# A change to a kernel

A Trainium2 kernel in raw Bass. Each change is traced through the code before it is run; then its result is given, and at the end why.

## The inputs

From the reference program:

~~~python
D_MODEL = 1024
BATCH = 1
SEQ = 256
DEPTH = 2
N_EVEN = (DEPTH + 1) // 2
N_ODD = DEPTH // 2
A_WIDTH = D_MODEL // 2
A_GROUP = 128
A_GROUPS = A_WIDTH // A_GROUP
A_CHUNK = 128
LN_EPS = 1e-5
B_WIDTH = D_MODEL // 2
B_HEAD = 64
B_HEADS = B_WIDTH // B_HEAD
LORA_W = 64
LORA_A = 64
LORA_G = 128
GN_EPS = 64e-5
SHIFT_W = 3 * B_WIDTH + LORA_W + LORA_A + LORA_G
EVEN_IN = 2 * A_WIDTH + SHIFT_W
C_HEAD = 64
C_HEADS = D_MODEL // C_HEAD
C_PATTERNS = ((128, 1), (512, 4), (2048, 16))
Q_BLOCK = 128
NEG_INF = -1e30
D_FF = 2816
CONV_WIDTH = 3
RMS_EPS = 1e-6
N_EVEN_2 = (DEPTH + 1) // 2
N_ODD_2 = DEPTH // 2
N_SUB = 3
FFN_RES = 0.5
D_FF_2 = ((8 * D_MODEL // 3 + 127) // 128) * 128
POOL_WINDOWS = (2, 4, 8, 16)
POOL_GROUPS = len(POOL_WINDOWS)
POOL_DIM = D_MODEL // 2
POOL_GROUP_DIM = POOL_DIM // POOL_GROUPS
D_SSM = D_MODEL
SSD_HEADDIM = 64
SSD_HEADS = D_SSM // SSD_HEADDIM
SSD_GROUPS = 2
D_STATE = 128
CONV_K = 4
CONV_DIM = D_SSM + 2 * SSD_GROUPS * D_STATE
def setup_inputs(seed=0):
    out = dict(first_inputs(seed))
    for name, value in second_inputs(seed + 1).items():
        if name != "x":
            out[name + "_2"] = value
    for name, value in third_inputs(seed + 2).items():
        if name != "x":
            out[name + "_3"] = value
    return out
def setup_inputs(seed=0):
    import zlib
    import numpy as np
    out = dict(_drawn_inputs(seed))
    spreads = {}
    factors = {'ev_ln_g': 5.213,
     'ev_ln_b': 4.75,
     'ev_b_s': 3.521,
     'ev_w2': 6.523,
     'ev_a0': 2.914,
     'ev_k_k': 8.0,
     'ev_k_a': 6.025,
     'ev_gn_g': 6.441,
     'ev_gn_b': 5.47,
     'od_norm': 8.0,
     'pool_scale_2': 5.388,
     'ssd_conv_b_2': 6.823,
     'ssd_d_2': 6.97,
     'ssd_norm_g_2': 3.486,
     'mla_q_norm_g_2': 8.0,
     'mla_kv_norm_g_2': 7.605,
     'gla_out_norm_3': 3.205,
     'conv_b_3': 4.033}
    for name, (base, spread) in spreads.items():
        noise = np.random.default_rng([zlib.crc32(name.encode()), seed]).standard_normal(out[name].shape)
        drawn = base * np.exp(spread * noise) if base else spread * noise
        out[name] = jnp.asarray(drawn.astype(out[name].dtype))
    for name, factor in factors.items():
        out[name] = (out[name] * factor).astype(out[name].dtype)
    return out
~~~

## The kernel

This version passes the check below. Parts that the changes do not touch are left out, as marked.

~~~python
from contextlib import ExitStack
import numpy as np
import concourse.bass as bass
from concourse import mybir
F32 = mybir.dt.float32
F32R = mybir.dt.float32r
I32 = mybir.dt.int32
ALU = mybir.AluOpType
ACT = mybir.ActivationFunctionType
P = 128
T = 256
NCH = T // P
D = 1024
KD = D // P
# ... lines 15 to 18 left out
SLOTS = 3
# ... lines 20 to 29 left out
BASE = {}
UNITS = 0
for _n, _k, _c in STREAM:
    BASE[_n] = UNITS
# ... lines 34 to 114 left out
def three_blocks(nc, dram, out, counts):
    S = Steps(counts)
    stack = ExitStack()
    with stack:
# ... lines 119 to 126 left out
        hf = sb("hf", [P, KD, T])
# ... lines 128 to 170 left out
        h_hi = sb("h_hi", [P, KD, T], F32R)
        h_lo = sb("h_lo", [P, KD, T], F32R)
# ... lines 173 to 185 left out
        def after(name):
            return steps[name.split(":")[0]], S.at(name)
        def step(name):
            S.mark(name)
            return steps[name.split(":")[0]], 1
# ... lines 191 to 208 left out
        ones, ident, blk64, tri = C("ones"), C("ident"), C("blk64"), C("tri", 256)
# ... lines 210 to 226 left out
        def lo(dve, n, i=0):
            if not isinstance(i, int) or n < UNITS:
                dve.wait_ge(hi_ready, n + 1 + i * 3)
                dve.tensor_tensor(w_lo[:, n % SLOTS], ring[:, n % SLOTS], w_hi[:, n % SLOTS],
                                  ALU.subtract).then_inc(lo_ready[n % SLOTS], 1)
# ... lines 232 to 241 left out
        def unit_by_kind(pe, n):
# ... lines 243 to 257 left out
            for k in range(KD):
                if n == 0 and k % 2 == 0:
                    pe.wait_ge(*after(f"dve:ev.lo{k // 2}"))
# ... lines 261 to 278 left out
        def a_unit(pe, n, bank, i=0, blocks=2, ks=KD, parts=None, mid=None):
            pe.wait_ge(lo_ready[n % SLOTS], n // SLOTS + 1 + i)
            s = n % SLOTS
            if parts:
# ... lines 283 to 289 left out
                for k in range(ks):
                    if k % 2 == 0:
                        pe.wait_ge(*after(f"dve:{parts}.lo{k // 2}"))
# ... lines 293 to 344 left out
        def norm_act_squares(act, tag, src, kb, eps, ready, dst=0):
            for q, (k, n) in enumerate(square_tiles(tag, kb)):
                for w in ready(q):
                    act.wait_ge(*w)
                act.activation(hf[:, dst + k:dst + k + n], src[:, k:k + n], ACT.Square).then_inc(*step(f"act:{tag}.sq{q}"))
# ... lines 350 to 383 left out
        def keep_warm(pe, n, bank=1, tag=None):
            for _ in range(n):
                if tag == "ev":
                    pe.matmul(ps[bank][:, 0:T], once[:, 0:P], once[:], start=True, stop=True)
                else:
                    pe.matmul(ps[bank][:, 0:T], ones, tri, start=True, stop=True)
# ... lines 390 to 442 left out
        def norm_pe_over(pe, tag):
            over = norm_banks(tag)[1]
            pe.wait_ge(*after(f"dve:{tag}.rstd"))
            for c in range(NCH):
                done = pe.matmul(ps[over][:, c * P:(c + 1) * P], rtok[:, c:c + 1].broadcast_to([P, P]), ident,
# ... lines 448 to 460 left out
        def twice_tables(dve):
            ones_at = twice_w[:].rearrange("p a k b -> p (a k) b")[:, :, 0]
            dve.tensor_copy(ones_at, ones[:, 0:2 * KD])
            for w, name in enumerate(TWICE.values()):
# ... lines 465 to 476 left out
        def norm_dve_parts(dve, tag, src, kb, gain, shift=None, dst=0, split=True, to=None):
            dve.wait_ge(*after(f"pe:{tag}.over"))
            rstd_over = ps[norm_banks(tag)[1]][:, 0:T]
            for k in range(kb):
                dve.scalar_tensor_tensor(out=hf[:, dst + k] if to is None else to[:, k], in0=src[:, k],
                                         scalar=gain(k), in1=rstd_over, op0=ALU.mult,
                                         op1=ALU.mult).then_inc(*step(f"dve:{tag}.h{k}"))
            for q in range(kb // 2 if split else 0):
                dve.wait_ge(*after(f"act:{tag}.hi{2 * q + 1}"))
                k = dst + 2 * q
                if shift is None:
                    done = dve.tensor_tensor(h_lo[:, k:k + 2], hf[:, k:k + 2], h_hi[:, k:k + 2], ALU.subtract)
                else:
                    for j in range(2):
                        done = dve.scalar_tensor_tensor(out=h_lo[:, k + j], in0=hf[:, k + j], scalar=shift(k + j),
                                                        in1=h_hi[:, k + j], op0=ALU.add, op1=ALU.subtract)
                done.then_inc(*step(f"dve:{tag}.lo{q}"))
        DOWN_BANKS = {"dil": (2, 3, 0, 1), "mla": (2, 3, 0, 1)}
        def residual_dve(dve, tag, last_unit, factor=None, between=None):
            if tag in TWICE:
                dve.wait_ge(*after(f"dve:{tag}.re7"))
            for q, (k, n) in enumerate(square_tiles(tag, KD)):
# ... lines 499 to 516 left out
        def b_stage_pe(pe, name, waits, tag, shift=0, begin=0):
            for l in range(begin, count[name]):
# ... lines 519 to 522 left out
                b_unit(pe, BASE[name] + l, 0, lambda kk: e_hi[:, 2 * l + kk - KD] if far else h_hi[:, (2 * l + kk + shift) % KD],
                       lambda kk: e_lo[:, 2 * l + kk - KD] if far else h_lo[:, (2 * l + kk + shift) % KD],
# ... lines 525 to 531 left out
        def b_stage_dve(dve, name, owed=0):
            for l in range(count[name] - owed):
                lo(dve, BASE[name] + l + SLOTS)
# ... lines 535 to 583 left out
        def a_stage_dve(dve, name, ch=None, behind={}):
            groups(dve, name, 0, ch or count[name], lambda n, i: lo(dve, n + SLOTS, i))
            for l in range(ch or count[name], count[name]):
                lo(dve, BASE[name] + l + SLOTS)
# ... lines 588 to 593 left out
        MOD_TURN = {name: [FFN_TURNS * q, FFN_TURNS * max(q - 2, 0)] for q, name in enumerate(MOD_FIRST)}
# ... lines 595 to 686 left out
        def ffn_dve(dve, name):
            f = int(name[3:])
            conv = name in conv_ffns
            def up(m, n, i):
# ... lines 691 to 706 left out
                if m % 2 == 0:
                    lo(dve, n + SLOTS, i)
# ... lines 709 to 715 left out
                if m % 2 == 1 and m < KF - 1:
                    lo(dve, n + SLOTS, i)
                if name in dve_alone:
                    dve.wait_ge(ghi_done, 22 * f + m + 1 + i * 2)
                    dst, src = (g_lo[:, m], g_hi[:, m]) if isinstance(i, int) else (g_lo[:, m + 2 * i], g_hi[:, m + 2 * i])
                    dve.tensor_tensor(dst, gf[:, e], src, ALU.subtract).then_inc(glo_done, 1)
# ... lines 722 to 728 left out
            def down(j, n, i):
                if name in dve_alone and j < 9:
                    lo(dve, n + SLOTS, i)
# ... lines 732 to 738 left out
        def ffn_pool(pool, name):
            f = int(name[3:])
            def up(m, n, i):
                pool.wait_ge(ghi_done, 22 * f + m + 1 + i * 2)
                dst, src = (g_lo[:, m], g_hi[:, m]) if isinstance(i, int) else (g_lo[:, m + 2 * i], g_hi[:, m + 2 * i])
                pool.tensor_tensor(dst, gf[:, m % 2], src, ALU.subtract).then_inc(glo_done, 1)
            def down(j, n, i):
                if j < 9:
                    lo(pool, n + SLOTS, i)
            ffn_order(pool, name, up, down)
        def ffn_pool_owed(pool, n):
            if n < UNITS:
                pool.wait_ge(lo_ready[(n - 1) % SLOTS], (n - 1) // SLOTS + 1)
                lo(pool, n)
        EB, EW = 5632, 9216
        ev_raw = carve(0, 22, T)
# ... lines 755 to 760 stand in the diff
        ev_vtok = carve(EW + 2048, NCH, 512)
        ev_ws = carve(EW + 3072, 4, P)
        ev_ya = carve(EW + 6656, 4, T)
        ev_w2a2 = carve(EW + 4608, 512)
# ... lines 765 to 772 left out
        ev_ar = carve(EW, 4, NCH, 2, P)
        ev_be = carve(EW + 2048, 4, NCH, P)
# ... lines 775 to 777 left out
        ev_bonus = carve(EW + 10752, 4, T)
        ev_m4 = [carve(EW + 6656, 8, 4, P), carve(5120, 8, 4, P)]
        ev_xq, ev_xo, ev_ltc = carve(1024, 16, 2, 64), carve(3072, 16, 64), carve(4096, 16, 64)
        ev_mt = [carve(EW + 6144, 4, 64), carve(EW + 11776, 4, 64)]
        ev_y = hf[:, 0:4].rearrange("p a b -> p (a b)").rearrange("p (m t) -> p m t", m=16)
        halves = [slice(0, 64), slice(64, P)]
# ... lines 784 to 793 left out
        ev_pair, ev_pairT, ev_ident = ev_lc[:, 0:64], ev_lc[:, 384:448], ev_lc[:, 448:512]
        ev_lev = ev_lc[:, 64:384].rearrange("p (l t) -> p l t", l=5)
        tri2 = tri.rearrange("p (e t) -> p e t", e=2)
        omka = sb("omka", [P, 4])
        omu = sb("omu", [P, 14])
        def bank(i, *shape):
            names = "abcde"[:len(shape)]
            return ps[i][:, 0:int(np.prod(shape))].rearrange(
                f"p ({' '.join(names)}) -> p {' '.join(names)}", **dict(zip(names[1:], shape[1:])))
        def by_block(ap, nb):
            return ap.unsqueeze(1).broadcast_to([P, nb, ap.shape[-1]])
        def by_token(ap, n):
            return ap.unsqueeze(len(ap.shape)).broadcast_to([*ap.shape, n])
        def ev_act_loads(act):
            s = load_sem("ev")
# ... lines 809 to 813 left out
            act.dma_start(gb_hot[0:33], dram["c_gla"][0:33, 0:384]).then_inc(load_sem("rel"), 16)
            act.dma_start(gb_rel[0:32], dram["rel_bias"]).then_inc(load_sem("rel"), 16)
            act.dma_start(gb_rel[32:33], dram["const"][0:1, CCOL["ones"]:CCOL["ones"] + 8]).then_inc(load_sem("rel"), 16)
            act.dma_start(ev_rows[0:1], dram["ev_rows"].rearrange("(a p) n -> a p n", a=1)).then_inc(s, 16)
# ... lines 818 to 828 stand in the diff
                                       ALU.mult).then_inc(*step(f"pool:ev.mt{n}"))
            for g in range(4):
                if g == 0:
                    pool.wait_ge(*after("pool:ev.mt19"))
                pool.wait_ge(*after(f"dve:ev.xx5_{g}"))
                copied = pool.tensor_copy(ev_xo[64:P, 4 * g:4 * g + 4], ev_xq[64:P, 4 * g:4 * g + 4, 1])
            copied.then_inc(*step("pool:ev.xo"))
        def ev_pe_early(pe):
            raw, pm = ev_raw, ev_pm
# ... lines 838 to 840 left out
            for l in range(2, EV_UNITS):
                if l == 3:
                    pe.wait_ge(z_free, zbase["ev_in"] + 2)
# ... lines 844 to 851 left out
                if l == 6:
                    pe.wait_ge(load_sem("ev"), 96)
                    pe.wait_ge(*after("act:ev.lora"))
                    pe.wait_ge(*after("dve:ev.xc"))
                    for c in range(NCH):
                        pe.matmul(ps[3 + c][:], pm[0:64, 12, c * P:(c + 1) * P], ev_w2a2[0:64], start=True, stop=False)
                        for b in (2 * c, 2 * c + 1):
                            done = pe.matmul(bank(5 + b // 2, 2, T)[:, b % 2], ev_w2a2[64:128, b * P:(b + 1) * P],
                                             pm[64:128, 12], start=True, stop=True)
# ... lines 861 to 875 left out
                if l == 10:
                    pe.wait_ge(*after("dve:ev.kkm"))
                    for b in range(4):
                        for c in range(NCH):
                            for e in range(2):
                                d = b * P + 64 * e
# ... lines 882 to 897 stand in the diff
            for b in range(4):
# ... lines 899 to 909 stand in the diff
                pe.matmul(ps[3 + c][:], ones[0:1], ev_rows[0:1, 1], start=True, stop=False, skip_group_check=True)
            for c in range(NCH):
                for g in range(4):
# ... lines 913 to 918 stand in the diff
            pe.wait_ge(*after("act:ev.g"))
            pe.wait_ge(*after("dve:ev.p11"))
            for c in range(NCH):
# ... lines 922 to 927 stand in the diff
                for b in range(4):
                    done = pe.transpose(bank((5, 2)[j], 4, P)[:, b], src[:, b, 0], ident)
# ... lines 930 to 959 stand in the diff
                    done = pe.matmul(ps[6][64 * e:64 * e + 64, 64 * h:64 * h + 64], ev_m4[0][:, h, 1, 64 * e:64 * e + 64],
                                     ev_v[:, 0, 64 * h:64 * h + 64], start=h == 0, stop=h == 7, skip_group_check=True)
            done.then_inc(*step("pe:ev.r0"))
            for h in range(0, 8, 2):
                for e in range(2):
                    pe.matmul(bank(7, 4, 64)[64 * e:64 * e + 64, h // 2], ev_m4[1][:, h, 1, 64 * e:64 * e + 64],
                              ev_v[:, 1, 64 * h:64 * h + 64], start=h == 0, stop=False, skip_group_check=True)
            pe.wait_ge(*after("act:ev.bk"))
            for l in range(6):
                for g in range(4):
# ... lines 970 to 975 left out
                    for q in range(4):
                        m, o = 4 * g + q, bank(n % 2, 8, 64)
                        if l == 5:
                            done = pe.matmul(o[64:P, q], ev_m4[g // 2][0:64, g % 2 + 2 * q, 3, 64:P], ev_xq[0:64, m, 0],
                                             start=True, stop=True)
                            continue
                        for e in halves:
                            done = pe.matmul(o[e, q], ev_mt[g % 2][e, q], ev_xq[e, m, 0], start=True, stop=True)
# ... lines 984 to 992 left out
            pe.wait_ge(*after("dve:ev.yalo"))
# ... lines 994 to 996 left out
            for h in range(1, 8, 2):
                for e in range(2):
                    pe.matmul(bank(6, 4, 64)[64 * e:64 * e + 64, h // 2], ev_m4[1][:, h, 1, 64 * e:64 * e + 64],
# ... lines 1000 to 1009 left out
            for h in range(8):
                r = ev_rows_of(h)
                done = pe.matmul(bank(7 - h % 2, 4, 64)[:, h // 2], ev_ar[r, h // 2, 1, 1], ev_z[r, h // 2], start=False,
# ... lines 1013 to 1020 left out
            for h in range(8):
                r = ev_rows_of(h)
                pe.matmul(bank(7, 4, P)[r, h // 2], ev_z[r, h // 2], ev_ar[r, h // 2, 1, 0], start=h < 2, stop=False,
# ... lines 1024 to 1030 left out
            for b in range(4):
                done = pe.matmul(bank(6 + b // 2, 2, T)[:, b % 2], blk64, ev_o[:, b], start=True, stop=True)
            done.then_inc(*step("pe:ev.om"))
            ev_out_part(pe, 1, 0, 7)
            pe.wait_ge(*after("act:ev.osq"))
            head_sums(pe, "ev.o", ps[0])
            ev_out_part(pe, 1, 7, 10)
# ... lines 1038 to 1043 stand in the diff
            for h in range(8):
                m, o = 8 * c + 4 * (h % 2) + h // 2, ps[c][:, 64 * h:64 * h + 64]
                pe.matmul(o[0:64], ev_xq[0:64, m, 1], ev_r[0:64, h], start=True, stop=True)
                done = pe.matmul(o[64:P], ev_xo[:, m], ev_r[:, h], start=True, stop=True)
            done.then_inc(*step(f"pe:ev.u{c}"))
        def ev_pe_values(pe, c, at, first):
            for h in range(8):
                pe.matmul(bank(at, 4, P)[ev_rows_of(h), h // 2], ev_v[:, c, 64 * h:64 * h + 64], ev_m4[c][:, h, 0],
                          start=first and h < 2, stop=False, skip_group_check=True)
        def ev_pe_corrections(pe, c, at):
            for h in range(8):
                done = pe.matmul(bank(at, 4, P)[ev_rows_of(h), h // 2], ev_u[:, h], ev_m4[c][:, h, 2], start=False, stop=h > 5,
                                 skip_group_check=True)
            done.then_inc(*step(f"pe:ev.o{c}"))
        def ev_out_part(pe, l, first, end):
# ... lines 1059 to 1062 left out
            for kk, b in [(i // 8, i % 8) for i in range(first, end)]:
                c = (8 * kk + b) * P
                done = product(pe, down_block(b, False), (w_hi[:, s, c:c + P], w_lo[:, s, c:c + P]), h_hi[:, 2 * l + kk],
                               h_lo[:, 2 * l + kk], l == 0 and kk == 0 and b % 2 == 0, False, skip_group_check=True)
            if end == 16:
                done.then_inc(unit_done, 1)
        def head_sums(pe, tag, sums):
            for b in range(4):
                done = token_sums(pe, sums, b, lambda c: slice(8 * c + 2 * b, 8 * c + 2 * b + 2), blk64[:, 0:P:64],
                                  NCH, True)
            done.then_inc(*step(f"pe:{tag}ss"))
        def head_over(pe, tag, first):
            pe.wait_ge(*after(f"dve:{tag}rs"))
            for c in range(NCH):
                for h in range(8):
                    done = pe.matmul(bank(first + h // 4, 2, T)[64 * (h % 2):64 * (h % 2) + 64, h // 2 % 2, c * P:(c + 1) * P],
                                     hroot[:, 1, 8 * c + h:8 * c + h + 1].broadcast_to([P, 64]), ident,
                                     start=True, stop=True)
            done.then_inc(*step(f"pe:{tag}over"))
# ... lines 1082 to 1090 stand in the diff
                    done = pe.matmul(o[0:64, q, 1], ev_y[64:P, m], ev_xq[64:P, m, 1], start=True, stop=True)
                    continue
                for e in halves:
                    pe.matmul(o[e, q, 0], ev_xq[e, m, 1], ev_y[e, m], start=True, stop=True)
                for e in halves:
                    done = pe.matmul(o[e, q, 1], ev_y[e, m], ev_xq[e, m, 1], start=True, stop=True)
            done.then_inc(*step(f"pe:ev.xx{l}_{g}"))
        def ev_act_early(act):
            raw, pm = ev_raw, ev_pm
            for l in range(EV_UNITS):
                n = BASE["ev_in"] + l
# ... lines 1102 to 1104 left out
                if 3 <= l < 10:
                    act.wait_ge(z_free, zbase["ev_in"] + l)
                    for b in ORDER[2 * l - 6:2 * l - 4]:
                        act.activation(pm[:, b], raw[:, raw_of[b]], ACT.Copy, scale=omu[:, b:b + 1]).then_inc(*step(f"act:ev.p{b}"))
                if l == 3:
                    act.wait_ge(*after("dve:ev.xc"))
                    act.activation(ev_sq, ev_xc, ACT.Square).then_inc(*step("act:ev.sq"))
                if l == 4:
                    act.wait_ge(*after("dve:ev.p13"))
                    act.activation(pm[0:64, 12], pm[0:64, 12], ACT.Tanh)
                    act.activation(pm[:, 13], pm[:, 13], ACT.Sigmoid).then_inc(*step("act:ev.lora"))
# ... lines 1116 to 1119 left out
                if l == 6:
                    act.wait_ge(*after("dve:ev.kk0"))
                    act.wait_ge(unit_done, BASE["ev_in"] + 1)
                    act.activation(hf[:, 0:4], ev_kk, ACT.Square).then_inc(*step("act:ev.kksq"))
# ... lines 1124 to 1131 left out
                if l == 8:
# ... lines 1133 to 1142 left out
                    done.then_inc(*step("act:ev.e2"))
                if l == 10:
                    act.wait_ge(*after("pe:ev.f"))
                    act.activation(ev_f, ps[7][:, 0:4], ACT.Exp, scale=-HALF_E).then_inc(*step("act:ev.f"))
                    act.wait_ge(*after("pe:ev.vT"))
# ... lines 1148 to 1150 left out
        def ev_act(act):
            raw, pm = ev_raw, ev_pm
# ... lines 1153 to 1159 left out
            act.dma_start(skew, gb_row[0:8].unsqueeze(1).broadcast_to([8, P, 384])).then_inc(load_sem("skew"), 16)
# ... lines 1161 to 1164 left out
            act.wait_ge(*after("dve:ev.ya"))
            act.activation(h_hi[:, 0:4], ev_ya, ACT.Copy).then_inc(*step("act:ev.yahi"))
            act.wait_ge(*after("pe:ev.bk"))
            for j in range(2):
                done = act.activation(ev_bk[:, j], ps[(5, 2)[j]][:], ACT.Copy)
# ... lines 1170 to 1176 stand in the diff
                    act.wait_ge(*after(f"pe:ev.y{n}"))
                    if l == 0 and g == 0:
                        act.wait_ge(*after("pe:ev.bonus"))
                        act.wait_ge(*after("dve:ev.kk"))
                    if l > 0:
                        act.wait_ge(*after(f"pe:ev.xx{l - 1}_{g}"))
                    r = slice(0 if l < 5 else 64, P)
# ... lines 1184 to 1186 left out
            act.activation(hf[:, 0:4], ev_oc, ACT.Square).then_inc(*step("act:ev.osq"))
# ... lines 1188 to 1190 left out
            for j in range(2):
                act.wait_ge(*after(f"dve:ev.yb{j}"))
                act.activation(h_hi[:, 4 + 2 * j:6 + 2 * j], ev_yb[:, 2 * j:2 * j + 2],
                               ACT.Copy).then_inc(*step(f"act:ev.ybhi{j}"))
# ... lines 1195 to 1201 stand in the diff
                                             op0=ALU.mult, op1=ALU.add).then_inc(*step("dve:ev.xc"))
                if 3 <= l < 10:
                    for b in ORDER[2 * l - 6:2 * l - 4]:
                        dve.wait_ge(*after(f"act:ev.p{b}"))
                        dve.scalar_tensor_tensor(out=pm[:, b, 1:T], in0=raw[:, raw_of[b], 0:T - 1], scalar=V("ev_mu", b),
                                                 in1=pm[:, b, 1:T], op0=ALU.mult, op1=ALU.add).then_inc(*step(f"dve:ev.p{b}"))
                if l == 5:
                    dve.wait_ge(*after("dve:ev.p7"))
                    for b in range(4):
                        done = dve.tensor_scalar(ev_kk[:, b], pm[:, 4 + b], V("ev_k_k", b), None, ALU.mult)
# ... lines 1212 to 1215 left out
                    dve.tensor_tensor(ev_xc, ev_xc, by_block(rstd[:], 4), ALU.mult).then_inc(*step("dve:ev.v1"))
                if l == 6:
                    dve.wait_ge(*after("dve:ev.v1"))
                    for b in range(4):
                        done = dve.tensor_scalar(ev_xc[:, b], ev_xc[:, b], V("ev_ln_g", b), V("ev_ln_b", b), ALU.mult, ALU.add)
                    done.then_inc(*step("dve:ev.vn"))
                if l == 7:
                    dve.wait_ge(*after("act:ev.a"))
                    for b in range(4):
                        done = dve.tensor_scalar(hf[:, 4 + b], ev_a[:, b], V("ev_k_a", b), omka[:, b:b + 1], ALU.mult, ALU.add)
                    done.then_inc(*step("dve:ev.ka1"))
                    dve.wait_ge(*after("dve:ev.ka1"))
                    dve.tensor_tensor(pm[:, 4:8], pm[:, 4:8], hf[:, 4:8], ALU.mult).then_inc(*step("dve:ev.k"))
                if l == 8:
# ... lines 1230 to 1233 left out
                    for b in range(4):
                        done = dve.scalar_tensor_tensor(out=hf[:, 4 + b], in0=pm[:, b], scalar=V("ev_r_k", b),
                                                        in1=pm[:, 4 + b], op0=ALU.mult, op1=ALU.mult)
                    done.then_inc(*step("dve:ev.rk"))
                    dve.wait_ge(*after("act:ev.kkr"))
                    dve.reciprocal(hroot[:, 1], hroot[:, 0]).then_inc(*step("dve:ev.krs"))
                if l == 10:
# ... lines 1241 to 1247 left out
                    dve.wait_ge(*after("pe:ev.vT"))
                    r4 = pm[:, 0:4].rearrange("p b (c t) -> p b c t", c=2)
                    dve.tensor_tensor(ev_ar[:, :, :, 0], r4, ev_e1[:, :, :, 0], ALU.mult)
                    dve.tensor_tensor(ev_ar[:, :, :, 1], ev_kk.rearrange("p b (c t) -> p b c t", c=2), ev_e1[:, :, :, 1],
                                      ALU.mult).then_inc(*step("dve:ev.ar"))
        def ev_dve_solved(dve, c):
            dve.wait_ge(*after(f"pe:ev.u{c}"))
            dve.tensor_scalar(ev_u.rearrange("p h v -> p (h v)"), ps[c][:], -1.0, None, ALU.mult).then_inc(*step(f"dve:ev.u{c}"))
        def ev_dve(dve):
# ... lines 1257 to 1311 stand in the diff
                if l == 3:
                    for b in range(4):
                        done = dve.tensor_scalar(ev_bonus[:, b], ev_bonus[:, b], V("ev_gn_b", b), None, ALU.add)
                    done.then_inc(*step("dve:ev.shift"))
# ... lines 1316 to 1335 left out
            for j in range(2):
                s = slice(2 * j, 2 * j + 2)
# ... lines 1338 to 1344 left out
                dve.tensor_tensor(ev_oc[:, s], ev_oc[:, s], ev_bonus[:, s], ALU.add).then_inc(*step(f"dve:ev.ob{j}"))
                dve.wait_ge(*after(f"dve:ev.ob{j}"))
                dve.tensor_tensor(ev_yb[:, s], ev_oc[:, s], ev_g[:, s], ALU.mult).then_inc(*step(f"dve:ev.yb{j}"))
            for j in range(2):
                dve.wait_ge(*after(f"act:ev.ybhi{j}"))
                dve.tensor_tensor(h_lo[:, 4 + 2 * j:6 + 2 * j], ev_yb[:, 2 * j:2 * j + 2], h_hi[:, 4 + 2 * j:6 + 2 * j],
                                  ALU.subtract).then_inc(*step(f"dve:ev.yblo{j}"))
# ... lines 1352 to 1408 left out
        def att_pe_step(pe, a, k):
            t, n = a["tag"], a["heads"] // 2
            if k < n:
# ... lines 1412 to 1416 left out
                for j in range(last + 1):
                    for c in range(NCH):
                        for e, h in enumerate(pair):
# ... lines 1420 to 1424 left out
            if m >= 0:
                pe.wait_ge(*after(f"act:{t}.pt{m}"))
                if m % 2 == 0 and m >= 4:
                    pe.wait_ge(*after(f"dve:{t}.lo{m // 2 - 2}"))
# ... lines 1429 to 1436 left out
            if 0 <= m < n:
# ... lines 1438 to 1440 left out
                for e in range(2):
                    for j in range(3):
                        done = pe.transpose(ps[4 + e][:, j * P:(j + 1) * P],
                                            a["s"][:, (2 * m + e) % 6, j * P:(j + 1) * P], ident)
# ... lines 1445 to 1475 left out
        def att_dve_step(dve, a, k, between=None):
# ... lines 1477 to 1493 left out
            if 0 <= m < n:
                pair = slice(2 * m, 2 * m + 2)
# ... lines 1496 to 1504 left out
            if m >= 0 and m % 2 == 1:
                j = m // 2
                dve.wait_ge(*after(f"act:{t}.hi{j}"))
                dve.tensor_tensor(a["to"][1][:, 2 * j:2 * j + 2], bank(6 + j % 2, 2, T), a["to"][0][:, 2 * j:2 * j + 2],
                                  ALU.subtract).then_inc(*step(f"dve:{t}.lo{j}"))
        def att_rows(a, h, c):
            return a["s"][:, h % 6, 0:P] if c == 0 else a["s"][:, h % 6, P:3 * P]
        def att_parts(a):
            return [f"dve:{a['tag']}.lo{j}" for j in range(a["heads"] // 4)]
# ... lines 1514 to 1531 left out
        def dil_pe(pe):
# ... lines 1533 to 1540 left out
            for l, (what, _) in enumerate(DIL_ORDER):
# ... lines 1542 to 1550 left out
            for l in range(4):
                if l < 3:
                    att(12 + l)
                pe.wait_ge(*after(f"dve:dil.att.lo{l}"))
# ... lines 1555 to 1558 left out
        def dil_act(act):
            b = BASE["qkv"]
            act.dma_start(dl_bias, dram["c_dil"]).then_inc(load_sem("dil"), 16)
            for l, (what, j) in enumerate(DIL_ORDER):
# ... lines 1563 to 1579 left out
        def dil_dve(dve):
            b = BASE["qkv"]
            for l in range(16):
                low = (lambda l=l: lo(dve, b + l + 2)) if 1 <= l <= 14 else None
# ... lines 1584 to 1615 left out
        def mla_pe(pe):
# ... lines 1617 to 1668 left out
            for l in range(4):
# ... lines 1670 to 1674 left out
                pe.wait_ge(*after(f"dve:mla.att.lo{l}"))
                b_unit(pe, BASE["mla_o"] + l, 0, lambda kk: n_hi[:, 2 * l + kk], lambda kk: n_lo[:, 2 * l + kk], l == 0, l == 3,
                       "mla" if l == 3 else None, banks=DOWN_BANKS["mla"], mid=(lambda: att(ML_HEAD[16])) if l == 2 else None)
        def mla_act(act):
# ... lines 1679 to 1681 left out
            def squares(tag, j, dst):
                act.wait_ge(z_free, z + (1 if tag == "mla.kv" else 2 + j))
                src = ml_kv_in if tag == "mla.kv" else ml_q_in[:, 2 * j:2 * j + 2]
                act.activation(hf[:, dst:dst + 2], src, ACT.Square).then_inc(*step(f"act:{tag}.sq{j}"))
            def halves():
                for k in range(2):
                    act.wait_ge(*after(f"dve:mla.kv.h{k}"))
                    act.activation(e_hi[:, k], hf[:, 6 + k], ACT.Copy).then_inc(*step(f"act:mla.kv.hi{k}"))
# ... lines 1690 to 1737 left out
        def mla_dve(dve):
# ... lines 1739 to 1748 left out
            dve.tensor_tensor(e_lo[:, 0:2], hf[:, 6:8], e_hi[:, 0:2], ALU.subtract).then_inc(*step("dve:mla.kv.lo0"))
# ... lines 1750 to 1757 left out
            dve.tensor_scalar(ml_turn, ml_turn, MAGIC, None, ALU.subtract).then_inc(*step("dve:mla.t1"))
# ... lines 1759 to 1818 left out
        def ssd_pool(pool):
# ... lines 1820 to 1834 left out
            pool.tensor_tensor(sd_pd, sd_pd, sd_u, ALU.subtract).then_inc(*step("pool:ssd.d"))
            for j in range(3):
                s = slice(2 * j, 2 * j + 2)
                pool.wait_ge(*after(f"dve:ssd.yz{j}"))
                pool.tensor_tensor(hf[:, s], sd_y[:, s], sd_y[:, s], ALU.mult).then_inc(*step(f"pool:ssd.gsq{j}"))
                if j == 1:
                    pool.wait_ge(*after("pool:ssd.gsq1"))
                    pool.tensor_tensor(hf[:, 0:2], hf[:, 0:2], hf[:, 2:4], ALU.add).then_inc(*step("pool:ssd.gs0"))
                if j == 2:
                    pool.wait_ge(*after("pool:ssd.gsq2"))
                    pool.tensor_tensor(hf[:, 4], hf[:, 4], hf[:, 5], ALU.add).then_inc(*step("pool:ssd.gs1"))
# ... lines 1846 to 1982 left out
        def ssd_act(act):
# ... lines 1984 to 2052 left out
            act.activation(hf[:, 6:8], sd_y[:, 6:8], ACT.Square).then_inc(*step("act:ssd.gsq3"))
# ... lines 2054 to 2063 left out
        def ssd_dve(dve):
# ... lines 2065 to 2151 left out
            def low(j):
# ... lines 2153 to 2155 left out
                dve.tensor_tensor(lo_, hf[:, 2 * j:2 * j + 2], hi_, ALU.subtract).then_inc(*step(f"dve:ssd.ylo{j}"))
# ... lines 2157 to 2188 left out
        def gla_pool(pool):
            for h in range(4):
                pool.wait_ge(*after(f"act:gla.gsq{h}"))
                pool.tensor_tensor(hf[:, 2 * h], hf[:, 2 * h], hf[:, 2 * h + 1], ALU.add).then_inc(*step(f"pool:gla.gpair{h}"))
        def gla_pe(pe):
# ... lines 2194 to 2276 left out
            for l in range(2):
                pe.wait_ge(*after(f"dve:gla.att.lo{1 - l}"))
# ... lines 2279 to 2281 left out
        def gla_act(act):
# ... lines 2283 to 2319 left out
            def squares():
                act.activation(root[:, 2:3], eps_at[1e-6], ACT.Sqrt)
                for h in range(4):
                    act.wait_ge(*after(f"pe:gla.o{h}"))
                    act.activation(hf[:, 2 * h:2 * h + 2], bank(2 + h, 2, T), ACT.Square).then_inc(*step(f"act:gla.gsq{h}"))
# ... lines 2325 to 2357 left out
        def gla_dve(dve):
# ... lines 2359 to 2399 left out
            def low():
                for h in range(4):
                    s = slice(2 * h, 2 * h + 2)
                    dve.wait_ge(*after(f"act:gla.ghi{h}"))
                    dve.tensor_tensor(p_lo[:, s], gl_r[:, s], p_hi[:, s], ALU.subtract).then_inc(*step(f"dve:gla.glo{h}"))
# ... lines 2405 to 2422 left out
            def last_low(q):
                s, p = slice(2 * q, 2 * q + 2), (2 * q + 4) % KD
                dve.wait_ge(*after(f"act:gla.mhi{q}"))
                dve.tensor_tensor(h_lo[:, p:p + 2], gl_mixed[:, s], h_hi[:, p:p + 2], ALU.subtract).then_inc(*step(f"dve:gla.mlo{q}"))
# ... lines 2427 to 2440 left out
        with nc.Block() as block:
            @block.sync
            def _(sp):
# ... lines 2444 to 2497 left out
                for q in range(4):
                    sp.wait_ge(*after(f"dve:{last}.h{2 * q + 1}"))
                    sp.dma_start(out[:, 2 * q * T:(2 * q + 2) * T],
                                 hf[:, 2 * q:2 * q + 2].rearrange("p k t -> p (k t)")).then_inc(stored, 16)
# ... lines 2502 to 2593 left out
def lay_out(a):
    at = {}
    def ev_in():
# ... lines 2597 to 2700 left out
~~~

## The check

Each version is built for the chip and then run in the instruction-level simulator with its race detector on. The run must end, and the outputs must be finite and agree with the reference within bounds. A version can fail by a data race, a semaphore race, a deadlock, NaN or inf, wrong values, a read of memory that it has not written, or a refusal by the build. The simulator fills memory that was never written with NaN and refuses most reads of bytes that still belong to an earlier tile.

## Change 1, to the kernel above

~~~diff
--- before.py
+++ after.py
@@ -755,6 +755,8 @@
         ORDER = (12, 13, 4, 5, 6, 7, 0, 1, 2, 3, 8, 9, 10, 11)
         raw_of = {b: 4 + j for j, b in enumerate(ORDER)}
         EV_UNITS = 11
+        EV_HEADS = list(range(8, 16)) + list(range(8))
+        EV_BANKS, EV_LOWER = (6, 7, 3, 2), (0, 1, 4, 5)
         ev_pm = carve(EB, 14, T)
         ev_xc = carve(EW, 4, T)
         ev_sq = carve(EW + 1024, 4, T)
@@ -818,11 +820,20 @@
         def ev_pool(pool):
             pool.wait_ge(load_sem("ev"), 96)
             pool.tensor_tensor(ev_ws, ev_ws, by_block(tri[:, 0:P], 4), ALU.mult).then_inc(*step("pool:ev.ws"))
+            def first_step(g):
+                pool.wait_ge(*after(f"act:ev.lt{g}"))
+                xt = ev_xq[:, 4 * g:4 * g + 4, 1]
+                pool.tensor_tensor(xt, ev_ltc[:, 4 * g:4 * g + 4], by_block(ev_pairT, 4), ALU.mult).then_inc(*step(f"pool:ev.xm{g}"))
+                pool.wait_ge(*after(f"pool:ev.xm{g}"))
+                pool.tensor_tensor(xt, by_block(ev_ident, 4), xt, ALU.subtract).then_inc(*step(f"pool:ev.xt{g}"))
             for l in range(5):
                 for g in range(4):
                     n = 4 * l + g
-                    if l == 0:
-                        pool.wait_ge(*after(f"act:ev.lt{g}"))
+                    if n < 2:
+                        first_step(g)
+                    if n == 2:
+                        first_step(2)
+                        first_step(3)
                     if n >= 2:
                         pool.wait_ge(*after(f"pe:ev.y{n - 2}"))
                     pool.tensor_tensor(ev_mt[g % 2], ev_ltc[:, 4 * g:4 * g + 4], by_block(ev_lev[:, l], 4),
@@ -882,16 +893,16 @@
                                 done = pe.matmul(ps[7][64 * e:64 * e + 64, b:b + 1], ev_sg[:, c, d:d + 64],
                                                  blk64[:, 64 - 64 * c:65 - 64 * c], start=c == 0, stop=c == 1)
                     done.then_inc(*step("pe:ev.f"))
-                    pe.wait_ge(*after("act:ev.e2"))
-                    head_over(pe, "ev.k", 5)
-                    pe.wait_ge(*after("dve:ev.vn"))
-                    for c in range(NCH):
-                        for k in range(4):
-                            done = pe.transpose(bank(3 + c, 4, P)[:, k], ev_xc[:, k, c * P:(c + 1) * P], ident)
-                    done.then_inc(*step("pe:ev.vT"))
                 if l >= 3:
                     pe.wait_ge(z_free, zbase["ev_in"] + l - 2)
                 a_unit(pe, BASE["ev_in"] + l, l % 3, 0)
+            pe.wait_ge(*after("act:ev.e2"))
+            head_over(pe, "ev.k", 5)
+            pe.wait_ge(*after("dve:ev.vn"))
+            for c in range(NCH):
+                for k in range(4):
+                    done = pe.transpose(bank(3 + c, 4, P)[:, k], ev_xc[:, k, c * P:(c + 1) * P], ident)
+            done.then_inc(*step("pe:ev.vT"))
         def ev_pe(pe):
             raw, pm = ev_raw, ev_pm
             pe.wait_ge(z_free, zbase["ev_in"] + EV_UNITS)
@@ -899,11 +910,6 @@
                 done = pe.matmul(bank(b // 2, 2, T)[:, b % 2], ev_g2[:, b * P:(b + 1) * P], pm[:, 13],
                                  start=True, stop=True)
             done.then_inc(*step("pe:ev.g"))
-            pe.wait_ge(*after("dve:ev.rk"))
-            pe.wait_ge(*after("act:ev.f"))
-            for b in range(4):
-                done = pe.matmul(bank(2 if b < 2 else 7, 2, T)[:, b % 2], blk64, hf[:, 4 + b], start=True, stop=True)
-            done.then_inc(*step("pe:ev.bonus"))
             pe.wait_ge(*after("act:ev.vtok"))
             pe.wait_ge(*after("pool:ev.ws"))
             for c in range(NCH):
@@ -913,6 +919,11 @@
                     done = pe.matmul(bank(3 + c, 4, P)[:, g], ev_vtok[:, c, g * P:(g + 1) * P], ev_ws[:, g], start=False,
                                      stop=g == 3, skip_group_check=True)
             done.then_inc(*step("pe:ev.mixed"))
+            pe.wait_ge(*after("dve:ev.rk"))
+            pe.wait_ge(*after("act:ev.f"))
+            for b in range(4):
+                done = pe.matmul(bank(2 if b < 2 else 7, 2, T)[:, b % 2], blk64, hf[:, 4 + b], start=True, stop=True)
+            done.then_inc(*step("pe:ev.bonus"))
             pe.wait_ge(*after("dve:ev.kk"))
             pe.wait_ge(load_sem("rel"), 48)
             pe.matmul(ps[6][0:8, 0:384], gb_rel[0:33], gb_hot[0:33], start=True, stop=True).then_inc(*step("pe:gla.bias"))
@@ -922,6 +933,7 @@
                 for b in range(4):
                     done = pe.transpose(bank(c, 4, P)[:, b], pm[:, 8 + b, c * P:(c + 1) * P], ident)
             done.then_inc(*step("pe:ev.v"))
+            keep_warm(pe, 3, 5)
             pe.wait_ge(*after("dve:ev.ka"))
             pe.wait_ge(*after("dve:ev.bonus"))
             for j, src in enumerate((ev_be, ev_ka)):
@@ -930,30 +942,22 @@
             done.then_inc(*step("pe:ev.bk"))
             pe.wait_ge(*after("dve:ev.kk"))
             pe.wait_ge(*after("act:gla.biasrow"))
-            for m in range(16):
+            for i, m in enumerate(EV_HEADS):
                 c, h = m // 8, m % 8
-                r = slice(64 * (h % 2), 64 * (h % 2) + 64)
-                if m >= 2:
-                    pe.wait_ge(*after(f"dve:ev.m4_{m - 2}"))
-                o = bank(6 + m % 2, 4, P)
+                r = halves[h % 2]
+                if i == 2:
+                    pe.wait_ge(*after("dve:ev.ya"))
+                if i == 3:
+                    pe.wait_ge(*after("act:ev.bk"))
+                if i >= 4:
+                    pe.wait_ge(*after(f"dve:ev.m4_{i - 4}"))
+                o = bank(EV_BANKS[i % 4], 4, P)
                 ar = ev_ar[r, h // 2, c]
                 pe.matmul(o[:, 0:2], ev_ka[r, h // 2, c], ar, start=True, stop=True)
                 done = pe.matmul(o[:, 2:4], ev_be[r, h // 2, c], ar, start=True, stop=True)
-                done.then_inc(*step(f"pe:ev.m4_{m}"))
-            pe.wait_ge(*after("act:ev.v"))
-            pe.wait_ge(*after("act:ev.bk"))
-            pe.wait_ge(*after("dve:ev.ya"))
-            for g in range(4):
-                if g >= 2:
-                    pe.wait_ge(*after(f"act:ev.lt{g - 2}"))
-                for q in range(4):
-                    c, h = g // 2, 2 * q + g % 2
-                    r = halves[h % 2]
-                    for e in halves:
-                        ar, be = ev_ar[r, h // 2, c, 1, e], ev_be[r, h // 2, c, e]
-                        pe.matmul(bank(g, 8, 64)[e, q], ar, be, start=True, stop=True)
-                        done = pe.matmul(bank(4 + g % 2, 8, 64)[e, q], be, ar, start=True, stop=True)
-                done.then_inc(*step(f"pe:ev.l{g}"))
+                done.then_inc(*step(f"pe:ev.m4_{i}"))
+                if i % 3 == 0 and 3 <= i <= 12:
+                    ev_pe_lower(pe, i // 3 - 1)
             pe.wait_ge(*after("dve:ev.m4_15"))
             for h in range(8):
                 for e in range(2):
@@ -1038,6 +1042,17 @@
             pe.wait_ge(*after("dve:ev.oc"))
             head_over(pe, "ev.o", 6)
             ev_out_part(pe, 1, 10, 16)
+        def ev_pe_lower(pe, g):
+            if g == 0:
+                pe.wait_ge(*after("act:ev.v"))
+            for q in range(4):
+                c, h = g // 2, 2 * q + g % 2
+                r = halves[h % 2]
+                for e in halves:
+                    ar, be = ev_ar[r, h // 2, c, 1, e], ev_be[r, h // 2, c, e]
+                    pe.matmul(bank(EV_LOWER[g], 8, 64)[e, q], ar, be, start=True, stop=True)
+                    done = pe.matmul(bank(EV_LOWER[g], 8, 64)[e, 4 + q], be, ar, start=True, stop=True)
+            done.then_inc(*step(f"pe:ev.l{g}"))
         def ev_rows_of(h):
             return slice(64 * (h % 2), 64 * (h % 2) + 64)
         def ev_pe_solve(pe, c):
@@ -1082,9 +1097,9 @@
         def ev_pe_update(pe, l, g):
             pe.wait_ge(*after(f"act:ev.y{4 * l + g}"))
             n = 4 * l + g
-            if n < 2:
-                pe.wait_ge(*after(f"act:ev.lt{n + 2}"))
-            o = bank((4, 5, 2, 3)[g], 4, 2, 64)
+            if l == 0:
+                pe.wait_ge(*after(f"pool:ev.xt{g}"))
+            o = bank(2 + g, 4, 2, 64)
             for q in range(4):
                 m = 4 * g + q
                 if l == 5:
@@ -1170,7 +1185,7 @@
             done.then_inc(*step("act:ev.bk"))
             for g in range(4):
                 act.wait_ge(*after(f"pe:ev.l{g}"))
-                act.activation(ev_ltc[:, 4 * g:4 * g + 4], bank(4 + g % 2, 8, 64)[:, 0:4], ACT.Copy).then_inc(*step(f"act:ev.lt{g}"))
+                act.activation(ev_ltc[:, 4 * g:4 * g + 4], bank(EV_LOWER[g], 8, 64)[:, 4:8], ACT.Copy).then_inc(*step(f"act:ev.lt{g}"))
             for l in range(6):
                 for g in range(4):
                     n = 4 * l + g
@@ -1195,7 +1210,8 @@
         def ev_dve_early(dve):
             raw, pm = ev_raw, ev_pm
             for l in range(EV_UNITS):
-                lo(dve, BASE["ev_in"] + l + SLOTS)
+                if l < 9:
+                    lo(dve, BASE["ev_in"] + l + SLOTS)
                 if l == 2:
                     dve.wait_ge(*after("pe:ev.mean"))
                     dve.scalar_tensor_tensor(out=ev_xc, in0=by_block(ps[6][:, 0:T], 4), scalar=-1.0 / 512, in1=raw[:, 0:4],
@@ -1257,55 +1273,53 @@
             raw, pm = ev_raw, ev_pm
             dve.wait_ge(z_free, zbase["ev_in"] + EV_UNITS)
             dve.wait_ge(*after("dve:ev.ar"))
-            dve.wait_ge(*after("pe:ev.bonus"))
-            for j in range(2):
-                done = dve.tensor_tensor(ev_bonus[:, 2 * j:2 * j + 2], bank((2, 7)[j], 2, T), pm[:, 8 + 2 * j:10 + 2 * j],
-                                         ALU.mult)
-            done.then_inc(*step("dve:ev.bonus"))
             dve.wait_ge(*after("pe:ev.mixed"))
             dve.wait_ge(*after("dve:ev.b"))
             dve.wait_ge(*after("act:ev.e2"))
             dve.tensor_tensor(ev_be, ev_a.rearrange("p b (c t) -> p b c t", c=2), ev_e2, ALU.mult)
             k4 = pm[:, 4:8].rearrange("p b (c t) -> p b c t", c=2)
             dve.tensor_tensor(ev_ka, k4, ev_e2, ALU.mult).then_inc(*step("dve:ev.ka"))
+            dve.wait_ge(*after("pe:ev.bonus"))
+            for j in range(2):
+                done = dve.tensor_tensor(ev_bonus[:, 2 * j:2 * j + 2], bank((2, 7)[j], 2, T), pm[:, 8 + 2 * j:10 + 2 * j],
+                                         ALU.mult)
+            done.then_inc(*step("dve:ev.bonus"))
             for c in range(NCH):
                 t = slice(c * P, (c + 1) * P)
                 done = dve.tensor_tensor(ev_ya[:, :, t], bank(3 + c, 4, P), raw[:, 18:22, t], ALU.mult)
             done.then_inc(*step("dve:ev.ya"))
-            dve.wait_ge(*after("act:ev.yahi"))
-            dve.tensor_tensor(h_lo[:, 0:4], ev_ya, h_hi[:, 0:4], ALU.subtract).then_inc(*step("dve:ev.yalo"))
-            for m in range(16):
-                dve.wait_ge(*after(f"pe:ev.m4_{m}"))
-                if m == 0:
+            for i, m in enumerate(EV_HEADS):
+                if i == 8:
+                    dve.wait_ge(*after("act:ev.yahi"))
+                    dve.tensor_tensor(h_lo[:, 0:4], ev_ya, h_hi[:, 0:4], ALU.subtract).then_inc(*step("dve:ev.yalo"))
                     dve.wait_ge(*after("dve:ev.yalo"))
-                if m == 8:
+                dve.wait_ge(*after(f"pe:ev.m4_{i}"))
+                if i == 0:
                     dve.wait_ge(*after("pe:ev.v"))
                     dve.wait_ge(*after("dve:ev.bonus"))
-                dve.tensor_tensor(ev_m4[m // 8][:, m % 8].rearrange("p (f e) t -> p f e t", f=2),
-                                  bank(6 + m % 2, 2, 2, P), tri2.unsqueeze(1).broadcast_to([P, 2, 2, P]), ALU.mult).then_inc(*step(f"dve:ev.m4_{m}"))
+                    dve.wait_ge(*after("dve:ev.ya"))
+                dve.tensor_tensor(ev_m4[m // 8][:, m % 8].rearrange("p (f e) t -> p f e t", f=2), bank(EV_BANKS[i % 4], 2, 2, P),
+                                  tri2.unsqueeze(1).broadcast_to([P, 2, 2, P]), ALU.mult).then_inc(*step(f"dve:ev.m4_{i}"))
             for g in range(4):
                 dve.wait_ge(*after(f"pe:ev.l{g}"))
-                xg = ev_xq[:, 4 * g:4 * g + 4]
-                dve.wait_ge(*after(f"act:ev.lt{g}"))
+                x = ev_xq[:, 4 * g:4 * g + 4, 0]
                 if g == 0:
                     dve.wait_ge(*after("act:ev.f"))
-                dve.tensor_tensor(xg[:, :, 0], bank(g, 8, 64)[:, 0:4], by_block(ev_pair, 4), ALU.mult)
-                dve.tensor_tensor(xg[:, :, 1], ev_ltc[:, 4 * g:4 * g + 4], by_block(ev_pairT, 4),
-                                  ALU.mult).then_inc(*step(f"dve:ev.x{g}"))
+                dve.tensor_tensor(x, bank(EV_LOWER[g], 8, 64)[:, 0:4], by_block(ev_pair, 4), ALU.mult).then_inc(*step(f"dve:ev.x{g}"))
                 dve.wait_ge(*after(f"dve:ev.x{g}"))
-                for e in range(2):
-                    done = dve.tensor_tensor(xg[:, :, e], by_block(ev_ident, 4), xg[:, :, e], ALU.subtract)
-                done.then_inc(*step(f"dve:ev.xx0_{g}"))
+                dve.tensor_tensor(x, by_block(ev_ident, 4), x, ALU.subtract).then_inc(*step(f"dve:ev.xx0_{g}"))
             for l in range(6):
                 for g in range(4):
                     dve.wait_ge(*after(f"pe:ev.xx{l}_{g}"))
-                    o = bank((4, 5, 2, 3)[g], 4, 2, 64)
+                    o = bank(2 + g, 4, 2, 64)
                     if l == 5:
                         done = dve.tensor_scalar(ev_xo[0:64, 4 * g:4 * g + 4], o[0:64, :, 1], -1.0, None, ALU.mult)
                     else:
                         v = ev_xq[:, 4 * g:4 * g + 4]
                         done = dve.tensor_tensor(v, v, o, ALU.subtract)
                     done.then_inc(*step(f"dve:ev.xx{l + 1}_{g}"))
+                if l < 2:
+                    lo(dve, BASE["ev_in"] + 9 + l + SLOTS)
                 if l == 2:
                     dve.wait_ge(*after("pe:ev.r0"))
                     dve.tensor_copy(ev_r.rearrange("p h v -> p (h v)"), ps[6][:]).then_inc(*step("dve:ev.r0"))
~~~

### Trace

1. Hunks in order.
 - Constants EV_HEADS, EV_BANKS (6,7,3,2), EV_LOWER (0,1,4,5).
 - `ev_pool`: `first_step` writes `ev_xq[...,1]`, with new steps xm/xt.
 - `ev_pe_early`: head_over (banks 5,6) and vT (banks 3,4) move behind the last `a_unit`.
 - `ev_pe`: bonus moves behind mixed; `keep_warm(pe, 3, 5)` is added; the m4 loop is reordered over four banks with the lower products interleaved.
 - `ev_pe_update` uses banks 2..5 and waits on `pool:ev.xt{g}`.
 - `ev_act` reads the lower products from the same bank as DVE, columns 4:8.
 - DVE: `lo` for l = 9, 10 is delayed; bonus moves behind ka; m4 order changes; the x work loses its transposed half and its lt wait.

2. Early move. Can PE or DVE block? `a_unit` 10 needs the low half of unit 10, issued by DVE at l=7. Its z_free wait is for 8 releases. DVE at l=10 waits for `pe:ev.vT`, which now follows `a_unit` 10 and needs only `act:ev.e2` (l=8), krs (l=8) and vn (l=6). There is no cycle. Banks 3..6 are disjoint from the a_unit banks 0..2. `ev_ar` overlays `ev_xc`, but its write still waits for vT.

3. Bonus behind mixed. Banks 2 and 7: z_free + 11 frees bank 2, and `act:ev.f` frees bank 7. DVE writes `ev_be` at EW+2048 over `ev_vtok` only after `pe:ev.mixed`. PE's bk transposes wait for both ka and bonus. The mixed product waits for vtok, not for bonus, so DVE ka to PE bonus to DVE bonus is acyclic.

4. `keep_warm(pe, 3, 5)`. It writes ps[5][:, 0:256] from ones and tri. The earlier tenant is k.over, whose consumer `dve:ev.kk` was waited for before gla.bias. The next tenant is the bk transpose on the same engine, and the Trainium skill's PSUM page says matmuls complete in program order. No reader sees the dummy product.

5. m4 loop on PE.
 - i=0: m=8, bank 6, freed by `act:gla.biasrow`.
 - i=1: bank 7, freed by `dve:ev.bonus`.
 - i=2: bank 3, held mixed, waits for `dve:ev.ya`.
 - i=3: m=11, bank 2, held bk, waits for `act:ev.bk`; then lower g=0 in bank 0 after `act:ev.v`.
 - i=6, 9, 12: lower g=1, 2, 3 in banks 1, 4, 5. Bank 4 is free through ya and bank 5 through act bk.
 - i=4: bank 6 again, waits for `dve:ev.m4_0`.
 - i=15: m=7, bank 2, waits for m4_11.
 r0 then waits for m4_15, so banks 6 and 7 are free.

6. DVE destinations. i=0..7 write `ev_m4[1]`, floats 5120..9216, over raw rows 20 and 21 and all of pm. Could raw or pm still be needed? Row reads end with `dve:ev.ya`, waited at i=0. Transposes of pm[8:12] end with `pe:ev.v`, waited; g used pm[13] earlier on PE; bonus is waited. From i=8, `ev_m4[0]` at EW+6656..EW+10752 covers `ev_ya`. The block at i=8 waits for `act:ev.yahi`, then issues and waits for yalo. Both overlays close.

7. Possible cycle through ACT: yahi needs ya, ya needs mixed; bk on ACT follows yahi. PE i=3 waits for bk, while DVE has passed ya before needing any m4. It runs.

8. Pool. All operands are SBUF: `ev_ltc`, `ev_pairT`, `ev_ident`, `ev_xq`. The constants share `ev_lc` with `ev_lev`, which Pool already reads after its load wait. n=0: wait lt0, xm0, wait xm0, xt0, mt0. n=1 likewise. n=2: first_step(2), first_step(3), wait y0, mt2. n=19: only y17 and mt19. lt2 and lt3 depend on PE's m4 loop, which precedes y0, so no cycle. PE's first update waits for xt{g}; DVE's later update of both halves waits for that PE product. The xq half is written before every printed read.

9. Does Pool's earlier write of floats 1024..3072, or of `ev_mt`, hit live bytes? PE may still read `ev_ka`, `ev_be` and `ev_ar` for i=4..15. be and ar sit at EW..EW+3072, clear of both. The address of `ev_ka` is in omitted lines, so that overlap stays open with no printed evidence for it. `ev_ltc` at 4096..5120 overlaps raw rows 16 to 19, but lt0 follows PE's wait for ya.

10. Lower banks. PE writes columns 0:4 and 4:8 of one bank. ACT lt{g} reads 4:8, and DVE x{g} reads 0:4 after `pe:ev.l{g}`. The old `dve.wait_ge(*after(f"act:ev.lt{g}"))` is gone. Are the two reads ordered otherwise? DVE's semaphore path through m4_15 does not include lt. So two reads of one bank lack a wait. They share no bytes and neither writes. The skill's PSUM page says ScalarE and VectorE reads of one bank and quadrant at the same time do collide.

11. How near are they in time? ACT can start lt3 after PE i=12. DVE reaches x3 only after m4_13, 14 and 15, each of 512 columns, then x and xx0 for g=0, 1, 2. lt3 moves 256 columns. For g=0, lt0 may start at i=3, about twelve heads ahead. Actual overlap needs ACT held for a long time, and it has nothing printed between its lt copies but the l waits. The hazard is possible, not certain.

12. Solve banks. y uses banks 0 and 1; its operand xq[...,0] comes from xx0, whose x step had already read the lower bank. The wait itself is in omitted lines. ACT lt0 and lt1 precede Pool's mt, also needed by y. Updates: bank 2 and 3 m4 reads ended by m4_15; banks 4 and 5 are covered by xt{g} (after lt{g}) and the x step behind y. DVE reads `bank(2 + g)`, matching PE.

13. Delayed `lo`. Before, l=9 and 10 issued units BASE+12 and BASE+13. Now the solve's l=0 and 1 issue the same two in the same order, so each lo_ready slot count is unchanged. Units 9 and 10 are finished on PE by then. The printed part with l=1 comes after the solve, so no printed consumer blocks on them.

14. Weighing. Overlays, counts and cycles close; the xq half is ordered by xt{g}. The riskiest new access is DVE's x read beside ACT's lt read in one bank. Both follow the line `done.then_inc(*step(f"pe:ev.l{g}"))`, touch disjoint columns and only read, and are spaced by DVE's m4 work rather than by a wait. A checker that objects to unordered reads of one bank would give B. The forecast is a pass with that reservation.

Verdict before the run: it passes the check (chance of passing: 66 in 100).

### Result

The version failed with a data race.

~~~text
PsumBankConflict: PSUM bank conflict (core 0): DVE READ(ps0) and the earlier Activation READ(ps0) both use PSUM bank 0, partitions 0-31, and nothing orders them: the earlier instruction is Activation instruction #97 and engine DVE is only synchronized with Activation instructions through #96.
Prior Instruction I-12624 : ACT Activation wait:S[pe_steps]>=22 out=[dt.float32@mix_set+4096:[[21504, 128], [1, 256]]] in=[dt.float32@ps0_set+256:[[512, 128], [1, 256]], 0, 1, 0] func=ActivationFunctionType.Copy  update:S[act_steps]++1
Current Instruction I-15119 : DVE TensorTensor wait:S[act_steps]>=39 out=[dt.float32@mix_set+1024:[[21504, 128], [128, 4], [1, 64]]] in=[dt.float32@ps0_set:[[512, 128], [1, 256]], dt.float32@ev_lc_set:[[512, 128], [0, 4], [1, 64]]] op=AluOpType.mult  update:S[dve_steps]++1
~~~

## Trying a fix

Step 10 found this. Activation #97 is `lt0`, reading ps0 from column 256; the DVE instruction is the `x0` product on columns 0:256. Its wait, act_steps>=39, belongs to `act:ev.f`. DVE is synchronized through #96 only. All four groups lack the removed `lt{g}` wait.

~~~diff
--- before.py
+++ after.py
@@ -1303,4 +1303,5 @@
             for g in range(4):
                 dve.wait_ge(*after(f"pe:ev.l{g}"))
+                dve.wait_ge(*after(f"act:ev.lt{g}"))
                 x = ev_xq[:, 4 * g:4 * g + 4, 0]
                 if g == 0:
~~~

Each DVE read of an `EV_LOWER` bank now follows ACT's completed read of that bank, in all four groups. ACT needs only `pe:ev.l{g}`, and every m4 product that lets PE reach it is already issued by DVE, so no cycle arises. No step or count changes. The remaining risk is an overlay that this race hid, such as Pool's earlier `ev_mt` write against `ev_ka`, whose address is not printed. Chance of passing: 85 in 100.

The patched version passed the check.

The pass confirms that waiting for `lt{g}` before `x{g}` orders the two readers, and the check found no second fault; the patched version was not run on a chip. The patch cures the fault by restoring one wait per group, and gives up only DVE's freedom to start `x{g}` before ACT's copy ends. The `pe:ev.l{g}` wait above it was redundant even without the patch, because DVE has by then waited for `pe:ev.m4_15`, which PE issues after `l3`. The pass also clears the `ev_mt` overlay that the forecast doubted, as far as the check sees.

## Why change 1 failed

The rule that decides is about the bank, not the bytes: the Trainium skill's PSUM page says that reads by ScalarE and VectorE in one bank and quadrant at the same time collide, disjoint columns included, giving an error and wrong data. Before the change DVE waited for `lt{g}`, and ACT read `bank(4 + g % 2, ...)` while DVE read `bank(g, ...)`. A chip suffers only if the reads coincide; DVE's work on the later heads makes that unlikely without excluding it.

The trace in hindsight. Step 14 went wrong. Step 10 had already found the removed wait, the shared bank and the missing semaphore path, and cited the page on which such reads collide. Step 14 then wrote that the reads are "spaced by DVE's m4 work rather than by a wait" and forecast a pass. It treated a likely gap in time as if it were order, though the check runs with its race detector on and lists a data race as a failure.

Step 11 holds as an estimate of overlap: `lt0` can start after i = 3, twelve heads before i = 15. It says nothing about order. Step 14's remark that the reads touch disjoint columns and only read offers no protection, as step 10 had said. Step 9 left the address of `ev_ka` open; the patched version passed with that overlay unchanged.

To carry over. When a change brings accesses by two different engines to the same PSUM bank and quadrant, or drops a wait between such accesses, look for a semaphore path between them, reads against reads included. Disjoint columns, read-only access or a long gap in time do not order them.
